# A change to a kernel

A Trainium2 kernel in Tile. Each change is traced through the code before it is run; then its result is given, and at the end why.

## The inputs

From the reference program:

~~~python
D_MODEL = 2048
BATCH = 1
SEQ = 256
DEPTH = 2
N_A_LAYERS = DEPTH // 2
N_B_LAYERS = DEPTH - N_A_LAYERS
RMS_EPS = 1e-6
ROPE_BASE = 10000.0
RET_HEADS = 8
RET_QK_DIM = D_MODEL // RET_HEADS
RET_V_DIM = 2 * D_MODEL // RET_HEADS
RET_CHUNK = 128
MLA_HEADS = D_MODEL // 128
MLA_NOPE_DIM = 128
MLA_ROPE_DIM = 64
MLA_V_DIM = 128
MLA_KV_RANK = 512
MLA_Q_RANK = 3 * MLA_KV_RANK
ATTN_BLOCK = 128
D_FF = 4 * D_MODEL
kernel_name = "yoco_retention_mla_hybrid"
_drawn_inputs = setup_inputs
def setup_inputs(seed: int = 0) -> dict:
    key = jax.random.key(seed)
    ks = jax.random.split(key, 24)
    f32 = jnp.float32
    out_gain = (2.0 * DEPTH) ** -0.5
    def w(k, shape, fan_in, gain=1.0):
        return jax.random.normal(k, shape, f32) * (gain * fan_in ** -0.5)
    def g(k, shape):
        return 1.0 + 0.02 * jax.random.normal(k, shape, f32)
    nA, nB = N_A_LAYERS, N_B_LAYERS
    ret_in_width = 2 * RET_HEADS * RET_QK_DIM + 2 * RET_HEADS * RET_V_DIM
    x = jax.random.normal(ks[0], (BATCH, SEQ, D_MODEL), f32)
    offset = jax.random.randint(ks[1], (BATCH, 1), 0, 1024, dtype=jnp.int32)
    positions = offset + jnp.arange(SEQ, dtype=jnp.int32)[None, :]
    return {
        "x": x,
        "positions": positions,
        "norm_mix": g(ks[2], (DEPTH, D_MODEL)),
        "norm_mlp": g(ks[3], (DEPTH, D_MODEL)),
        "ret_w_in": w(ks[4], (nA, D_MODEL, ret_in_width), D_MODEL),
        "ret_w_out": w(ks[5], (nA, RET_HEADS * RET_V_DIM, D_MODEL), RET_HEADS * RET_V_DIM, out_gain),
        "kv_norm_in": g(ks[6], (D_MODEL,)),
        "mla_w_kv_down": w(ks[7], (D_MODEL, MLA_KV_RANK + MLA_ROPE_DIM), D_MODEL),
        "mla_kv_norm": g(ks[8], (MLA_KV_RANK,)),
        "mla_w_kv_up": w(ks[9], (MLA_KV_RANK, MLA_HEADS * (MLA_NOPE_DIM + MLA_V_DIM)), MLA_KV_RANK),
        "mla_k_nope_norm": g(ks[10], (MLA_NOPE_DIM,)),
        "mla_k_pe_norm": g(ks[11], (MLA_ROPE_DIM,)),
        "mla_w_dq": w(ks[12], (nB, D_MODEL, MLA_Q_RANK), D_MODEL),
        "mla_q_norm": g(ks[13], (nB, MLA_Q_RANK)),
        "mla_w_uq": w(ks[14], (nB, MLA_Q_RANK, MLA_HEADS * (MLA_NOPE_DIM + MLA_ROPE_DIM)), MLA_Q_RANK),
        "mla_q_nope_norm": g(ks[15], (nB, MLA_NOPE_DIM)),
        "mla_q_pe_norm": g(ks[16], (nB, MLA_ROPE_DIM)),
        "mla_w_o": w(ks[17], (nB, MLA_HEADS * MLA_V_DIM, D_MODEL), MLA_HEADS * MLA_V_DIM, out_gain),
        "mlp_w1": w(ks[18], (DEPTH, D_MODEL, D_FF), D_MODEL),
        "mlp_w2": w(ks[19], (DEPTH, D_FF, D_MODEL), D_FF, out_gain),
    }
def setup_inputs(seed=0):
    import zlib
    import numpy as np
    out = dict(_drawn_inputs(seed))
    spreads = {}
    factors = {'norm_mix': 4.4,
     'norm_mlp': 3.551,
     'kv_norm_in': 8.0,
     'mla_kv_norm': 8.0,
     'mla_k_nope_norm': 8.0,
     'mla_k_pe_norm': 8.0,
     'mla_q_norm': 8.0,
     'mla_q_nope_norm': 8.0,
     'mla_q_pe_norm': 8.0}
    for name, (base, spread) in spreads.items():
        noise = np.random.default_rng([zlib.crc32(name.encode()), seed]).standard_normal(out[name].shape)
        drawn = base * np.exp(spread * noise) if base else spread * noise
        out[name] = jnp.asarray(drawn.astype(out[name].dtype))
    for name, factor in factors.items():
        out[name] = (out[name] * factor).astype(out[name].dtype)
    return out
~~~

## The kernel

This version passes the check below. Parts that the changes do not touch are left out, as marked.

~~~python
import itertools
import math
from contextlib import ExitStack
import numpy as np
import concourse.bass as bass
import concourse.tile as tile
from concourse import mybir
from concourse._compat import with_exitstack
F32 = mybir.dt.float32
F32R = mybir.dt.float32r
BF16 = mybir.dt.bfloat16
I32 = mybir.dt.int32
AF = mybir.ActivationFunctionType
ALU = mybir.AluOpType
AX = mybir.AxisListType
PSUM = bass.MemoryType.PSUM
P = 128
NT = 2
S = NT * P
D = 2048
KD = D // P
NB = 4
EPS = 1e-6
RH, RDK, RDV = 8, 256, 512
NOPE, ROPE, MV, KVR, QR = 128, 64, 128, 512, 1536
KV_NBS, Q_NB = (320, 256), 384
GROUPS = (4, 4, 4, 4)
SEVEN = (3, 5, 7)
PI = math.pi
G_MIX0, G_MLP0, G_KV, G_MIX1, G_MLP1 = 0, 16, 32, 48, 64
G_CKV, G_CQ, G_KN, G_QN, G_ALL = 80, 84, 96, 97, 98
C_INVR, C_INVM, C_MASK, C_ID, C_ALL = 0, 128, 160, 544, 672
MAGIC = 1.5 * 2.0**23
MAGIC_HI = 1.5 * 2.0**35
def _pi_parts():
    two_pi = 2 * PI
    c1 = round(two_pi * 2**9) / 2**9
    c2 = round((two_pi - c1) * 2**23) / 2**23
    return c1, c2, two_pi - c1 - c2
@with_exitstack
def yoco(ctx: ExitStack, tc: tile.TileContext, a):
    nc = tc.nc
    pool = ctx.enter_context(tc.tile_pool(name="sb", bufs=1))
    psum = ctx.enter_context(tc.tile_pool(name="ps", bufs=1, space=PSUM))
    def f2k(shape, name, dtype=F32):
        return pool.tile([P, *shape], dtype, tag="f2k", bufs=14, name=name)
    def small(w, name):
        return pool.tile([P, w], F32, tag="small", bufs=36, name=name)
    def shaped(t, shape):
        v = t[:, : math.prod(shape)]
        return v.rearrange("p (a b) -> p a b", a=shape[0]) if len(shape) == 2 else v
    def bank(tag, shape, name):
        t = psum.tile([P, 512], F32, tag=tag, bufs=4 if tag == "acc" else 2, name=name)
        return shaped(t, shape)
    def two_banks(name):
        return psum.tile([P, 2, 512], F32, tag="at", bufs=1, name=name)
    def act_tile(name, dtype=F32R):
        return pool.tile([P, 2, 2, S], dtype, tag="act", bufs=24, name=name)
    queue = []
    clock, count = [0], itertools.count()
    def later(n, fn):
        queue.append((clock[0] + n, next(count), fn))
    def run_first():
        i = min(range(len(queue)), key=lambda i: queue[i][:2])
        due, _, fn = queue.pop(i)
        fn()
    def tick():
        clock[0] += 1
        while queue and min(q[0] for q in queue) <= clock[0]:
            run_first()
    def need(items, n):
        while len(items) < n:
            run_first()
    gains = pool.tile([P, G_ALL], F32, name="gains")
    cst = pool.tile([P, C_ALL], F32, name="cst")
    pos_i = pool.tile([P, NT], I32, name="pos_i")
    gpe = pool.tile([P, 2 * ROPE], F32, name="gpe")
    nc.scalar.dma_start(gains, a["gains"])
    ident = cst[:, C_ID : C_ID + P]
    mask = cst[:, C_MASK : C_MASK + 3 * P]
    neg_half = pool.tile([P, 16], F32, name="neg_half")
    nc.gpsimd.memset(neg_half, -0.5)
    warm = small(1, "warm")
    nc.scalar.copy(warm, neg_half[:, 0:1])
    nc.gpsimd.dma_start(pos_i, a["pos"])
    nc.gpsimd.dma_start(cst[:, :C_MASK], a["cst"][:, :C_MASK])
    dram = ctx.enter_context(tc.tile_pool(name="dr", bufs=1, space=bass.MemoryType.DRAM))
    x_home = [[dram.tile([P, 512], F32, name=f"xh_{t}_{b}") for b in range(NB)] for t in range(NT)]
    x = [[None] * NB for t in range(NT)]
    def x_tiles(home, name, apart=0):
        def bring(b):
            both = act_tile(f"x_{name}{b}", F32)
            for t in range(NT):
                x[t][b] = both[:, t].rearrange("p i s -> p (i s)")
                nc.gpsimd.dma_start(x[t][b], home(t, b))
        for b in range(NB):
            if apart:
                later(b * apart, lambda b=b: bring(b))
            else:
                bring(b)
    def gain(col):
        return gains[:, col : col + 1]
    def rstd(total, n, w, name):
        m = small(w, f"{name}_m")
        nc.gpsimd.tensor_scalar(m, total, 1.0 / n, EPS, op0=ALU.mult, op1=ALU.add)
        r = small(w, f"{name}_r")
        nc.gpsimd.tensor_tensor(r, m, neg_half[:, :w], op=ALU.pow)
        return r
    def rstds(total, sizes, name):
        w = total.free_size()
        m, r = small(w, f"{name}_m"), small(w, f"{name}_r")
        view = m.rearrange("p (t i h) -> p t i h", t=NT, i=len(sizes))
        for i, n in enumerate(sizes):
            nc.vector.tensor_scalar(view[:, :, i], total[:, :, i], 1.0 / n, EPS, op0=ALU.mult, op1=ALU.add)
        nc.gpsimd.tensor_tensor(r, m, neg_half[:, :w], op=ALU.pow)
        return r.rearrange("p (t i h) -> p t i h", t=NT, i=len(sizes))
    def square_sum(src, acc, name):
        junk = pool.tile([P, 512], BF16, tag="junk", bufs=2, name=f"{name}_sq")
        nc.scalar.activation(junk[:, : src.free_size()], src, AF.Square, accum_out=acc)
    def split(h, l, src, scale=None):
        if scale is None:
            nc.scalar.copy(h, src)
            nc.vector.tensor_tensor(l, src, h.bitcast(F32), op=ALU.subtract)
        else:
            nc.scalar.activation(h, src, AF.Copy, scale=scale)
            nc.vector.scalar_tensor_tensor(
                l, src, scale, h.bitcast(F32), op0=ALU.mult, op1=ALU.subtract
            )
    def split_act(v, src, scales=(None, None)):
        if scales == (None, None):
            split(v[:, :, 0], v[:, :, 1], src)
        else:
            for j in range(2):
                split(v[:, j, 0], v[:, j, 1], src[:, j], scales[j])
    def transposed(srcs, name):
        tp = bank("tp", [2, S], name)
        for j in range(2):
            for t in range(NT):
                nc.tensor.transpose(tp[:, j, t * P : (t + 1) * P], srcs(t, j), ident)
        return tp
    def stream(w, chunk, cols, name, use, done=None, before=None):
        raw = pool.tile([P, 2048], F32, tag="raw", bufs=3, name=f"{name}_raw")
# ... lines 143 to 145 left out
        for half in range(2):
            wh = pool.tile([P, 1024], F32R, tag="wh", bufs=5, name=f"{name}_wh{half}")
            wl = pool.tile([P, 1024], F32R, tag="wl", bufs=5, name=f"{name}_wl{half}")
# ... lines 149 to 164 left out
        tick()
    def piece(w, chunk, acc, act, g, nk, nb, name, before=None, done=None):
        if before is None:
            need(act, 2 * g + 2)
        def use(half, wh, wl):
            for j in range(2):
                k = g * 4 + half * 2 + j
# ... lines 172 to 180 left out
        )
    def gemm_t(w, chunk0, act, nk, name, done):
        acc = accs(512, name)
        n = nk // 8
        for g in range(n):
            need(act, 4 * g + 4)
            def use(half, wh, wl):
                for j in range(4):
                    k = g * 8 + half * 4 + j
                    a = act[k // 2][:, k % 2]
                    for f in range(2):
                        cols = slice(j * 256 + f * P, j * 256 + (f + 1) * P)
                        def low():
                            nc.tensor.matmul(acc[f][:, 0:S], wl[:, cols], a[:, 0], start=False, stop=False)
                        if k > 0:
                            low()
                        nc.tensor.matmul(
                            acc[f], wh[:, cols], a.rearrange("p i s -> p (i s)"), start=k == 0, stop=k == nk - 1
                        )
                        if k == 0:
                            low()
            stream(w, chunk0 + g, 2048, f"{name}{g}", use, (lambda: done(acc)) if g == n - 1 else None)
    def quad(w, chunk, x, mm, name):
        raw = pool.tile([P, 2048], F32, tag="raw", bufs=3, name=f"{name}_raw")
        nc.sync.dma_start(raw, w[chunk])
        v, more = x
        def a(t, k):
            return [v[:, k, i, t * P : (t + 1) * P] for i in range(2)]
        def s(n):
            return [more[:, n // 2, i, n % 2 * P : (n % 2 + 1) * P] for i in range(2)]
        def parts(src, n, part):
            wh = pool.tile([P, 1024], F32R, tag="wh", bufs=5, name=f"{name}_wh{part}")
            wl = pool.tile([P, 1024], F32R, tag="wl", bufs=5, name=f"{name}_wl{part}")
            split(wh[:, : n * 512], wl[:, : n * 512], src)
            return [[i[:, j * 512 : (j + 1) * 512] for i in (wh, wl)] for j in range(n)]
        if more is None:
            b11, b22 = parts(raw[:, 0:1024], 2, 0)
            mm("c11", a(0, 0), b11)
            mm("c21", a(1, 0), b11)
            mm("c12", a(0, 1), b22)
            mm("c22", a(1, 1), b22)
            b12, b21 = parts(raw[:, 1024:], 2, 1)
            mm("c12", a(0, 0), b12)
            mm("c22", a(1, 0), b12)
            mm("c11", a(0, 1), b21)
            mm("c21", a(1, 1), b21)
            return
        b11, b22 = parts(raw[:, 0:1024], 2, 0)
        u = [pool.tile([P, 2, 512], F32, tag="us", bufs=2, name=f"{name}_u{i}") for i in range(2)]
        nc.vector.tensor_tensor(
            u[0], raw[:, 0:1024].rearrange("p (i n) -> p i n", i=2),
            raw[:, 1024:1536].unsqueeze(1).to_broadcast([P, 2, 512]), op=ALU.add,
        )
        nc.vector.tensor_tensor(u[1][:, 0], u[0][:, 0], raw[:, 512:1024], op=ALU.add)
        nc.vector.tensor_tensor(u[1][:, 1], u[1][:, 0], raw[:, 1536:], op=ALU.add)
        mm("p1", a(0, 0), b11)
        mm("c12", s(3), b22)
        (b21,) = parts(raw[:, 1536:], 1, 1)
        mm("c11", a(0, 1), b21)
        u2, u4 = parts(u[1].rearrange("p i n -> p (i n)"), 2, 2)
        mm("c21", a(1, 1), u4)
        mm("p6", s(2), u2)
        u1, u3 = parts(u[0].rearrange("p i n -> p (i n)"), 2, 3)
        mm("p5", s(1), u1)
        mm("p7", s(0), u3)
    def gemm_pair(w, chunk0, act, kinds, name, done):
        made = {}
        total, count = {}, {}
        for seven in kinds:
            for key in ("c11", "c12", "c21"):
                total[key] = total.get(key, 0) + (1 if seven else 2)
            for key in ("p1", "p5", "p6", "p7") if seven else ("c22", "c22"):
                total[key] = total.get(key, 0) + 1
        def get(key):
            if key not in made:
                if key in ("p6", "p7"):
                    both = two_banks(f"{name}_p67")
                    made["p6"], made["p7"] = both[:, 0], both[:, 1]
                else:
                    made[key] = bank("tp" if key[0] == "p" else "acc", [512], f"{name}_{key}")
            return made[key]
        def mm(key, lhs, rhs):
            dst, n = get(key), count.get(key, 0)
            count[key] = n + 1
            (ah, al), (bh, bl) = lhs, rhs
            nc.tensor.matmul(dst, ah, bh, start=n == 0, stop=False)
            nc.tensor.matmul(dst, ah, bl, start=False, stop=False)
            nc.tensor.matmul(dst, al, bh, start=False, stop=n == total[key] - 1)
        for i in range(len(kinds)):
            need(act, i + 1)
            quad(w, chunk0 + i, act[i], mm, f"{name}{i}")
            if i == len(kinds) - 1:
                queue.append((clock[0] + 1, -1, lambda: pair_out(made, name, done)))
            tick()
    def pair_out(c, name, done):
        o = {}
        for key in ("c22", "c12", "c11", "c21", "p1", "p5"):
            o[key] = f2k([512], f"{name}_{key}")
            nc.scalar.copy(o[key], c[key])
        v, u = (f2k([512], f"{name}_{i}") for i in "vu")
        nc.vector.tensor_tensor(v, c["p6"], o["p1"], op=ALU.add)
        nc.vector.tensor_tensor(u, c["p7"], v, op=ALU.add)
        def rest():
            nc.vector.tensor_tensor(v, o["p5"], v, op=ALU.subtract)
            nc.vector.tensor_tensor(o["p5"], o["p5"], u, op=ALU.subtract)
            done([[(o["c11"], o["p1"]), (o["c12"], v)], [(o["c21"], u), (o["c22"], o["p5"])]])
        later(1, rest)
    def summed(c):
        for row in c:
            for block in row:
                nc.vector.tensor_tensor(block[0], block[0], block[1], op=ALU.add)
        return [[block[0] for block in row] for row in c]
    def with_sums(blocks, name):
        blocks = blocks.rearrange("p j (t n) -> p (j t) n", t=NT)
        sums = f2k([4, P], f"{name}_sum")
        nc.vector.tensor_tensor(sums[:, 0:2], blocks[:, 0:2], blocks[:, 1:4:2], op=ALU.subtract)
        nc.vector.tensor_tensor(sums[:, 2], sums[:, 1], blocks[:, 0], op=ALU.subtract)
        nc.vector.tensor_tensor(sums[:, 3], blocks[:, 2], sums[:, 2], op=ALU.add)
        more = act_tile(f"{name}_more")
        split_act(more, sums.rearrange("p (j t) n -> p j (t n)", j=2))
        return more
    def accs(nb, name):
        return [bank("acc", [nb], f"{name}_acc{t}") for t in range(NT)]
    def gemm(w, chunk0, act, nk, nb, name, done, before=None):
        acc = accs(nb, name)
        n = nk // 4
        for g in range(n - 1):
            piece(w, chunk0 + g, acc, act, g, nk, nb, name, before)
        last_piece(w, chunk0, acc, act, nk, nb, name, done, before)
    def last_piece(w, chunk0, acc, act, nk, nb, name, done, before=None):
        g = nk // 4 - 1
        piece(w, chunk0 + g, acc, act, g, nk, nb, name, before, done)
    def gemm_blocks(w, chunk_of, act, nk, name, done):
        n = nk // 4
        first = [accs(512, f"{name}{b}") for b in range(2)]
        for b in range(2):
            for g in range(n - 1):
                piece(w, chunk_of(b) + g, first[b], act, g, nk, 512, f"{name}{b}")
        for b in range(2):
            last_piece(w, chunk_of(b), first[b], act, nk, 512, f"{name}{b}", lambda acc, b=b: done(b, acc))
        for b in range(2, NB):
            gemm(w, chunk_of(b), act, nk, 512, f"{name}{b}", lambda acc, b=b: done(b, acc))
    def x_block_t(blocks, b, g0s, outs, name, sums):
        for k2 in range(2):
# ... lines 325 to 327 left out
            for g0, out in zip(g0s, outs):
# ... lines 329 to 339 left out
                else:
                    split_act(v, tp, scales)
                    out.append((v, None))
    def x_rstd(ss, name):
        r = []
        for t in range(NT):
# ... lines 346 to 348 left out
        return r
    def add_to_x(acc, b, ss, name):
        for t in range(NT):
            for part in acc[t] if isinstance(acc[t], tuple) else (acc[t],):
                nc.vector.tensor_tensor(x[t][b], part, x[t][b], op=ALU.add)
            if ss is not None:
                square_sum(x[t][b], ss[t][:, b : b + 1], f"{name}_{t}{b}")
    def into_next(ss, g0s, outs, r, name, sums=False):
        def done(b, acc):
            add_to_x(acc, b, ss, name)
            blocks = [x[t][b] for t in range(NT)]
            for t in range(NT):
                nc.gpsimd.dma_start(x_home[t][b], blocks[t])
            later(1, lambda: x_block_t(blocks, b, g0s, outs, name, sums))
            if b == NB - 1:
                r.extend(x_rstd(ss, name))
        return done
    c1, c2, c3 = _pi_parts()
    pos_f = pool.tile([P, NT], F32, name="pos_f")
    def sincos(inv, w, name):
        n = NT * w
        def f2k(shape, name):
            return shaped(act_tile(name, F32).rearrange("p j i s -> p (j i s)"), shape)
# ... lines 372 to 385 left out
        part = f2k([2, n], f"{name}_part")
        def less(dst, src, kk, c):
            nc.gpsimd.tensor_scalar(part, kk, c, None, op0=ALU.mult)
            nc.gpsimd.tensor_tensor(dst, src, part, op=ALU.subtract)
        less(r, both, kh, c1)
        for kk, c in ((kl, c1), (kh, c2), (kl, c2), (k, c3)):
            less(r, r, kk, c)
        nc.gpsimd.tensor_scalar(r[:, 1], r[:, 1], PI / 2, None, op0=ALU.add)
        nc.gpsimd.tensor_scalar(k, r, 1 / (2 * PI), MAGIC, op0=ALU.mult, op1=ALU.add)
        nc.gpsimd.tensor_scalar(k, k, -MAGIC, None, op0=ALU.add)
        for c in (c1, c2 + c3):
            less(r, r, k, c)
        lim = 3.1415925
        nc.gpsimd.tensor_scalar(r, r, lim, -lim, op0=ALU.min, op1=ALU.max)
        def finish():
            sc = f2k([2, n], f"{name}_sc")
            nc.scalar.activation(sc, r, AF.Sin)
            return sc.rearrange("p i (t w) -> p i t w", t=NT)
        return finish
    scale = (NOPE + ROPE) ** -0.5
    rope_tab = pool.tile([P, 2, S], F32, tag="us", bufs=2, name="rope_tab")
    pe_tabs = [[pool.tile([P, 2, ROPE], F32, name=f"petab{t}{i}") for i in range(2)] for t in range(NT)]
    gqn = pool.tile([P, 1], F32, name="gqn")
    def mla_tables():
        sm = mla_sc[0]()
        for t in range(NT):
            for i, s in ((0, 1.0), (1, scale)):
                tab = pe_tabs[t][i]
                g = gpe[:, i * ROPE : (i + 1) * ROPE]
                for half in range(2):
                    cols = slice(half * 32, half * 32 + 32)
                    other = slice(32 - half * 32, 64 - half * 32)
                    nc.vector.scalar_tensor_tensor(
                        tab[:, 0, cols], sm[:, 1, t], s, g[:, cols], op0=ALU.mult, op1=ALU.mult
                    )
                    nc.vector.scalar_tensor_tensor(
                        tab[:, 1, cols], sm[:, 0, t], s * (2 * half - 1), g[:, other], op0=ALU.mult, op1=ALU.mult
                    )
    def ret_tables():
        nc.vector.tensor_copy(pos_f, pos_i)
        ret_sc.append(sincos(cst[:, C_INVR : C_INVR + 128], 128, "tr"))
    def scale_tables():
        r0.extend(x_rstd(ss0, "n0"))
        sc = ret_sc[0]()
        scaled = f2k([2, NT, P], "tr_scaled")
        for t in range(NT):
            nc.vector.tensor_scalar(scaled[:, :, t], sc[:, :, t], r0[t], None, op0=ALU.mult)
        def turn():
            nc.scalar.copy(rope_tab, transposed(lambda t, j: scaled[:, j, t], "tr_tp"))
        later(2, turn)
    act0, r0, y_act, ret_sc, mla_sc = [], [], [], [], []
    def first_inputs(c):
        t = f2k([2, S], f"x0t_{c}")
        nc.sync.dma_start(t, a["xt"][:, 2 * c : 2 * c + 2, :])
        v = act_tile(f"a0_{c}")
        split_act(v, t, [gain(G_MIX0 + 2 * c + j) for j in range(2)])
        act0.append(v)
    ss0 = [small(NB, f"ss0_{t}") for t in range(NT)]
    def x_in(t, b):
        return a["x"][t * P : (t + 1) * P, b * 512 : (b + 1) * 512]
    def load_x(b):
        for t in range(NT):
            x0 = f2k([512], f"x0_{t}{b}")
            nc.sync.dma_start(x0, x_in(t, b))
            square_sum(x0, ss0[t][:, b : b + 1], f"n0_{t}{b}")
    def start(half):
        first_inputs(half)
        if half == 3:
            ret_tables()
        if half == 7:
            nc.sync.dma_start(cst[:, C_MASK:], a["cst"][:, C_MASK:])
            nc.sync.dma_start(gpe, a["gpe"])
            for b in range(NB):
                later(1 + b, lambda b=b: load_x(b))
            later(4, scale_tables)
            later(12, lambda: mla_sc.append(sincos(cst[:, C_INVM : C_INVM + 32], 32, "tm")))
            later(20, mla_tables)
    def ret_rope(acc, out, name, wait):
        u = f2k([2, S], f"{name}_u")
        for i in range(2):
            nc.scalar.copy(u[:, i], acc[i][:, S:])
            nc.vector.tensor_tensor(u[:, i], acc[i][:, 0:S], u[:, i], op=ALU.add)
        def rotate():
            q = f2k([2, S], f"{name}_q")
            v = f2k([2, S], f"{name}_v")
            cos = rope_tab[:, 1].unsqueeze(1).to_broadcast([P, 2, S])
            nc.vector.tensor_tensor(q, u, cos, op=ALU.mult)
            for i in range(2):
                nc.vector.tensor_tensor(v[:, i], u[:, 1 - i], rope_tab[:, 0], op=ALU.mult)
            nc.vector.tensor_tensor(q[:, 0], q[:, 0], v[:, 0], op=ALU.subtract)
            nc.vector.tensor_tensor(q[:, 1], q[:, 1], v[:, 1], op=ALU.add)
            out.append(q)
        later(wait, rotate)
    def ret_scores(h, qk, out):
        dec = f2k([S], f"dec{h}")
        nc.sync.dma_start(dec, a["decay"][h])
        def go():
            q, k = qk
            sc = bank("tp", [3 * P], f"sc{h}")
            for m in range(NT):
                dst = sc[:, m * S : m * S + S - m * P]
                for j in range(2):
                    nc.tensor.matmul(dst, k[:, j, m * P : (m + 1) * P], q[:, j, m * P : S], start=j == 0, stop=j == 1)
            st = f2k([3 * P], f"st{h}")
            nc.vector.tensor_tensor(st[:, 0:S], sc[:, 0:S], dec, op=ALU.mult)
            nc.vector.tensor_tensor(st[:, S:], sc[:, S:], dec[:, 0:P], op=ALU.mult)
            sh = f2k([3 * P], f"sh{h}", F32R)
            sl = f2k([3 * P], f"sl{h}", F32R)
            split(sh, sl, st)
            out.extend((sh, sl))
        return go
    def ret_out(h, s, v, gate):
        o = two_banks(f"o{h}")
        ys = []
        for t in range(NT):
            for m in range(t + 1):
                lo = m * S + (t - m) * P
                sh, sl = (i[:, lo : lo + P] for i in s)
                vh, vl = v[m]
                nc.tensor.matmul(o[:, t], sh, vh, start=m == 0, stop=False)
                nc.tensor.matmul(o[:, t], sh, vl, start=False, stop=False)
                nc.tensor.matmul(o[:, t], sl, vh, start=False, stop=m == t)
        for t in range(NT):
            so = small(1, f"so{h}{t}")
            square_sum(o[:, t], so, f"o{h}{t}")
            ro = rstd(so, RDV, 1, f"o{h}{t}")
            y = f2k([512], f"y{h}{t}")
            nc.vector.scalar_tensor_tensor(y, o[:, t], ro, gate[t], op0=ALU.mult, op1=ALU.mult)
            ys.append(y)
        def turn():
            for k2 in range(2):
                tp = transposed(lambda t, j: ys[t][:, (2 * k2 + j) * P : (2 * k2 + j + 1) * P], f"ytp{h}{k2}")
                yt = act_tile(f"y{h}{k2}")
                split_act(yt, tp)
                y_act.append(yt)
        later(2, turn)
    for h in range(RH):
        qk, gate, v, s = [], [], [], []
        wait = 7 if h == 0 else 0
        def gated(acc, h=h, gate=gate, wait=wait):
            src = acc
            if wait:
                src = [f2k([512], f"gate_raw{t}") for t in range(NT)]
                for t in range(NT):
                    nc.scalar.copy(src[t], acc[t])
            def silu():
                for t in range(NT):
                    g = f2k([512], f"gate{h}{t}")
                    nc.scalar.activation(g, src[t], AF.Silu, scale=r0[t])
                    gate.append(g)
            later(wait, silu)
        def valued(acc, h=h, v=v, s=s, gate=gate):
            for t in range(NT):
                vh = f2k([512], f"vh{h}{t}", F32R)
                vl = f2k([512], f"vl{h}{t}", F32R)
                split(vh, vl, acc[t], r0[t])
                v.append((vh, vl))
            later(1, lambda: ret_out(h, s, v, gate))
        def keyed(acc, h=h, qk=qk, s=s, wait=wait):
            ret_rope(acc, qk, f"rk{h}", max(wait - 4, 0))
            later(max(wait - 4, 0) + 1, ret_scores(h, qk, s))
        gemm(a["ret_w_gv"], h * 4, act0, KD, 512, f"rg{h}", gated, None if h else start)
        gemm_t(
            a["ret_w_qk"], h * 2, act0, KD, f"rq{h}",
            lambda acc, h=h, qk=qk, wait=wait: ret_rope(acc, qk, f"rq{h}", max(wait - 2, 0)),
        )
        gemm_t(a["ret_w_qk"], (RH + h) * 2, act0, KD, f"rk{h}", keyed)
        gemm(a["ret_w_gv"], (RH + h) * 4, act0, KD, 512, f"rv{h}", valued)
    ss = [small(NB, f"ss1_{t}") for t in range(NT)]
    act, r = [], []
    x_tiles(x_in, "ro")
    gemm_blocks(
        a["ret_w_out"], lambda b: b * 8, y_act, 32, "ro", into_next(ss, [G_MLP0], [act], r, "n1", True)
    )
    def mlp(layer, act, r, done):
        w1, w2 = a[f"mlp_w1_{layer}"], a[f"mlp_w2_{layer}"]
        f0 = 0
        for gi, nf in enumerate(GROUPS):
            hid, blocks = [], []
            kinds = [i in SEVEN for i in range(2 * nf)]
            last = gi == len(GROUPS) - 1
            def up(c, p, hid=hid, blocks=blocks):
                need(r, NT)
                c = summed(c)
                for t in range(NT):
                    for i in range(2):
                        nc.scalar.activation(c[t][i], c[t][i], AF.Relu, scale=r[t])
                def turn(i):
                    for q in (2 * i, 2 * i + 1):
                        name = f"hid{layer}_{p}{q}"
                        tp = transposed(
                            lambda t, j: c[t][q // 2][:, (q % 2 * 2 + j) * P : (q % 2 * 2 + j + 1) * P], f"{name}_tp"
                        )
                        u = f2k([2, S], f"{name}_u")
                        nc.scalar.activation(u, tp, AF.Square)
                        v = act_tile(name)
                        split_act(v, u)
                        blocks.append((v, with_sums(u, name) if len(blocks) in SEVEN else None))
                        hid.append(v)
                later(0, lambda: turn(0))
                later(1, lambda: turn(1))
            for p in range(f0 // 2, (f0 + nf) // 2):
                gemm_pair(
                    w1, p * 8, act, [i in SEVEN for i in range(8)], f"u{layer}_{p}", lambda c, p=p, up=up: up(c, p)
                )
            if last:
                x_tiles(lambda t, b: x_home[t][b], f"mlp{layer}", 2)
            for p in range(2):
                if last and p:
                    for b in (2, 3):
                        need(hid, 2 * nf)
                        gemm(
                            a[f"mlp_w2t_{layer}"], (b - 2) * nf, hid, 4 * nf, 512, f"d{layer}_{gi}{b}",
                            lambda acc, b=b: done(b, acc),
                        )
                    continue
                def add(c, p=p, last=last):
                    for j in range(2):
                        b = 2 * p + j
                        if last:
                            later(2 * j, lambda b=b, j=j: done(b, [c[t][j] for t in range(NT)]))
                            continue
                        for t in range(NT):
                            for part in c[t][j]:
                                nc.gpsimd.dma_start(x_home[t][b], part, accum_op=ALU.add)
                gemm_pair(w2, p * 32 + 2 * f0, blocks, kinds, f"d{layer}_{gi}{p}", add)
            f0 += nf
    ss = [small(NB, f"ss2_{t}") for t in range(NT)]
    act_kv, act_q, r2 = [], [], []
    mlp(0, act, r, into_next(ss, [G_KV, G_MIX1], [act_kv, act_q], r2, "n2"))
    need(r2, 2)
    def pe_rope(dst, u, src, t, i, heads):
        def tab(j, lo, n):
            return pe_tabs[t][i][:, j, lo : lo + n].unsqueeze(1).to_broadcast([P, heads, n])
        nc.vector.tensor_tensor(dst, src, tab(0, 0, 64), op=ALU.mult)
        nc.vector.tensor_tensor(u[:, :, 0:32], src[:, :, 32:64], tab(1, 0, 32), op=ALU.mult)
        nc.vector.tensor_tensor(u[:, :, 32:64], src[:, :, 0:32], tab(1, 32, 32), op=ALU.mult)
        nc.vector.tensor_tensor(dst, dst, u, op=ALU.add)
    down = [[], []]
    sck = [small(2, f"sck{t}") for t in range(NT)]
    rc, ckv = [], []
    kpe_t = pool.tile([P, 2, S], F32R, name="kpe_t")
# ... lines 628 to 653 left out
        def turn():
            tp = transposed(lambda t, j: kps[t][:, j].rearrange("p h c -> p (h c)"), "kpe_tp")
            nc.scalar.copy(kpe_t, tp)
            for k2 in range(2):
                tp = transposed(lambda t, j: down[t][k2][:, j * P : (j + 1) * P], f"ckvtp{k2}")
                v = act_tile(f"ckv{k2}")
                split_act(v, tp, [gain(G_CKV + 2 * k2 + j) for j in range(2)])
                ckv.append(v)
# ... lines 662 to 665 left out
    cq, rq = [], []
# ... lines 667 to 677 left out
        def turn():
            for k2 in range(2):
                tp = transposed(lambda t, j: cqb[t][:, (2 * k2 + j) * P : (2 * k2 + j + 1) * P], f"cqtp{b}{k2}")
                v = act_tile(f"cq{b}{k2}")
                split_act(v, tp, [gain(G_CQ + b * 4 + 2 * k2 + j) for j in range(2)])
                cq.append(v)
# ... lines 684 to 686 left out
    k_t, v_s, vs = [], [], []
    def keyed(acc, b):
        if b % 2 == 0:
            vs.append(act_tile(f"v{b}", F32))
        vt = vs[-1][:, b % 2].rearrange("p t (h c) -> p t h c", h=2)
        v_s.append(vt)
        kr = []
        s2 = small(2 * NT, f"skn{b}").rearrange("p (t i h) -> p t i h", t=NT, i=1)
        for t in range(NT):
            src = acc[t].rearrange("p (h c) -> p h c", h=2)
            k = f2k([2, 2, NOPE], f"kn{b}{t}")
            nc.scalar.activation(k[:, 0], src[:, :, 0:NOPE], AF.Copy, scale=rc[t])
            nc.scalar.activation(vt[:, t], src[:, :, NOPE:], AF.Copy, scale=rc[t])
            nc.vector.tensor_tensor(k[:, 1], k[:, 0], k[:, 0], op=ALU.mult)
            nc.vector.reduce_sum(s2[:, t, 0], k[:, 1], axis=AX.X)
            kr.append(k)
        rn = rstds(s2, [NOPE], f"kn{b}")
        for t in range(NT):
            k = kr[t]
            nc.vector.tensor_tensor(
                k[:, 1], k[:, 0], rn[:, t, 0].unsqueeze(2).to_broadcast([P, 2, NOPE]), op=ALU.mult
            )
        def turn():
            tp = transposed(lambda t, j: kr[t][:, 1, j], f"kntp{b}")
            kt = act_tile(f"kt{b}")
            split(kt[:, 0], kt[:, 1], tp, gain(G_KN))
            k_t.append(kt)
        later(2, turn)
    for b in range(8):
        gemm(a["mla_w_kv_up"], b, ckv, 4, 512, f"ku{b}", lambda acc, b=b: keyed(acc, b))
    nc.vector.tensor_scalar(gqn, gain(G_QN), scale, None, op0=ALU.mult)
    o_act = []
    def query(acc, b):
# ... lines 720 to 746 left out
        def turn():
            tp = transposed(lambda t, j: qr[t][0][:, j, 0:NOPE], f"qntp{b}")
            raw = f2k([2, S], f"qt{b}")
            nc.scalar.activation(raw, tp, AF.Copy, scale=gqn)
            qt = [f2k([2, S], f"qt{b}{i}", F32R) for i in range(2)]
            split(qt[0], qt[1], raw)
            later(1, lambda: turn_pe(qt))
        def turn_pe(qt):
            tp = transposed(lambda t, j: qr[t][1][:, j].rearrange("p i c -> p (i c)"), f"qptp{b}")
            qpe = f2k([2, S], f"qpe{b}", F32R)
            nc.scalar.copy(qpe, tp)
            later(2, lambda: score(b, qt, qpe))
        later(3, turn)
    def score(b, qt, qpe):
        sc = two_banks(f"s{b}")
        for hh in range(2):
            for t in range(NT):
                dst = sc[:, hh, t * P : t * P + (t + 1) * P]
                qs = slice(t * P, (t + 1) * P)
                n = (t + 1) * P
                qh, ql = (i[:, hh, qs] for i in qt)
                kh, kl = (k_t[b][:, i, hh, :n] for i in range(2))
                nc.tensor.matmul(dst, qh, kh, start=True, stop=False)
                nc.tensor.matmul(dst, qh, kl, start=False, stop=False)
                nc.tensor.matmul(dst, ql, kh, start=False, stop=False)
# ... lines 772 to 794 left out
        def turn():
            pt = []
            for hh in range(2):
                tp = bank("tp", [3 * P], f"ptp{b}{hh}")
                for i, src in enumerate((p[0][:, hh], p[1][:, hh, 0:P], p[1][:, hh, P:])):
                    nc.tensor.transpose(tp[:, i * P : (i + 1) * P], src, ident)
                o = f2k([3 * P], f"pt{b}{hh}")
                nc.scalar.copy(o, tp)
                pt.append(o)
            later(2, lambda: values(b, pt))
        later(3, turn)
    def values(b, pt):
        o = bank("tp", [2, S], f"ao{b}")
        for hh in range(2):
            nc.tensor.matmul(o[:, hh], v_s[b][:, 0, hh], pt[hh][:, 0:S], start=True, stop=False)
            nc.tensor.matmul(o[:, hh, P:S], v_s[b][:, 1, hh], pt[hh][:, S:], start=False, stop=True)
        v = act_tile(f"ot{b}")
        split_act(v, o)
        o_act.append(v)
    for b in range(8):
        gemm(a["mla_w_uq"], b * 3, cq, 12, Q_NB, f"uq{b}", lambda acc, b=b: query(acc, b))
    ss = [small(NB, f"ss3_{t}") for t in range(NT)]
    act, r = [], []
    x_tiles(lambda t, b: x_home[t][b], "wo")
    gemm_blocks(a["mla_w_o"], lambda b: b * 4, o_act, KD, "wo", into_next(ss, [G_MLP1], [act], r, "n3", True))
    def finish(b, acc):
        add_to_x(acc, b, None, "")
        for t in range(NT):
            nc.sync.dma_start(a["out"][t * P : (t + 1) * P, b * 512 : (b + 1) * 512], x[t][b])
    mlp(1, act, r, finish)
    while queue:
        run_first()
def _chunks(w, nb, kb=4):
    k, n = w.shape
    w = w.reshape(k // (kb * P), kb, P, n // nb, nb).transpose(3, 0, 2, 1, 4)
    return np.ascontiguousarray(w).reshape(-1, P, kb * nb)
def _quads(w):
    k, n = w.shape
    w = w.reshape(k // 256, 2, P, n // 1024, 2, 512).transpose(3, 0, 2, 1, 4, 5)
    w = np.stack([w[:, :, :, 0, 0], w[:, :, :, 1, 1], w[:, :, :, 0, 1], w[:, :, :, 1, 0]], axis=3)
    return np.ascontiguousarray(w).reshape(-1, P, 2048)
# ... lines 836 to 842 left out
    cst = np.zeros((P, C_ALL), f)
# ... lines 844 to 852 left out
def kernel(**inputs):
    import concourse.bacc as bacc
    from concourse.bass_utils import run_bass_kernel_spmd
    g = {n: np.asarray(v) for n, v in inputs.items()}
    x = g["x"][0]
    def cols(v):
        return v.reshape(-1, P).T
    mix, mlp = g["norm_mix"], g["norm_mlp"]
    gains = np.concatenate(
        [cols(v) for v in (
            mix[0], mlp[0], g["kv_norm_in"], mix[1], mlp[1], g["mla_kv_norm"], g["mla_q_norm"][0],
            g["mla_k_nope_norm"], g["mla_q_nope_norm"][0],
        )], axis=1)
    gpe = np.concatenate([g["mla_k_pe_norm"], g["mla_q_pe_norm"][0]])
    cst, dec = _constants()
    w_in = g["ret_w_in"][0]
    arrays = {
        "x": x,
        "xt": x.T.reshape(KD, P, S).transpose(1, 0, 2),
        "pos": g["positions"].reshape(NT, P).T,
        "gains": gains,
        "gpe": np.broadcast_to(gpe, (P, 2 * ROPE)),
        "cst": cst,
        "decay": dec,
        "ret_w_qk": _chunks(w_in[:, : 2 * RH * RDK], RDK, 8),
        "ret_w_gv": _chunks(np.concatenate([w_in[:, -RH * RDV :], w_in[:, 2 * RH * RDK : -RH * RDV]], axis=1), RDV),
        "ret_w_out": _chunks(g["ret_w_out"][0], 512),
        "mla_w_kv_up": _chunks(g["mla_w_kv_up"], 512),
        "mla_w_dq": _chunks(g["mla_w_dq"][0], 512),
        "mla_w_uq": _chunks(g["mla_w_uq"][0], Q_NB),
        "mla_w_o": _chunks(g["mla_w_o"][0], 512),
    }
    down = g["mla_w_kv_down"]
    arrays["mla_w_kv_down_0"] = _chunks(np.concatenate([down[:, :256], down[:, 512:]], axis=1), KV_NBS[0])
    arrays["mla_w_kv_down_1"] = _chunks(down[:, 256:512], KV_NBS[1])
    for i in range(2):
        arrays[f"mlp_w1_{i}"] = _quads(g["mlp_w1"][i])
        arrays[f"mlp_w2_{i}"] = _quads(g["mlp_w2"][i])
        arrays[f"mlp_w2t_{i}"] = _chunks(g["mlp_w2"][i][-512 * GROUPS[-1] :, 1024:], 512)
    arrays = {n: np.ascontiguousarray(v) for n, v in arrays.items()}
    nc = bacc.Bacc("TRN2", target_bir_lowering=False, num_devices=1)
    aps = {
        n: nc.dram_tensor(f"in_{n}", v.shape, mybir.dt.from_np(v.dtype), kind="ExternalInput").ap()
        for n, v in arrays.items()
    }
    aps["out"] = nc.dram_tensor("out_0", (S, D), F32, kind="ExternalOutput").ap()
# ... lines 899 to 903 left out
~~~

## The check

Each version is built for the chip and then run in the instruction-level simulator with its race detector on. The run must end, and the outputs must be finite and agree with the reference within bounds. A version can fail by a data race, a semaphore race, a deadlock, NaN or inf, wrong values, a read of memory that it has not written, or a refusal by the build. The simulator fills memory that was never written with NaN and refuses most reads of bytes that still belong to an earlier tile. Tile gives a tile its slot at its first write; tiles of one tag take their slots in the order in which the code first writes them, while other ready work may be reordered; a deadlock over slots is found when the kernel is built.

## Change 1, to the kernel above

~~~diff
--- before.py
+++ after.py
@@ -82,22 +82,25 @@
     nc.gpsimd.memset(neg_half, -0.5)
     warm = small(1, "warm")
     nc.scalar.copy(warm, neg_half[:, 0:1])
-    nc.gpsimd.dma_start(pos_i, a["pos"])
-    nc.gpsimd.dma_start(cst[:, :C_MASK], a["cst"][:, :C_MASK])
     dram = ctx.enter_context(tc.tile_pool(name="dr", bufs=1, space=bass.MemoryType.DRAM))
     x_home = [[dram.tile([P, 512], F32, name=f"xh_{t}_{b}") for b in range(NB)] for t in range(NT)]
     x = [[None] * NB for t in range(NT)]
-    def x_tiles(home, name, apart=0):
+    def x_tiles(name):
         def bring(b):
             both = act_tile(f"x_{name}{b}", F32)
             for t in range(NT):
                 x[t][b] = both[:, t].rearrange("p i s -> p (i s)")
-                nc.gpsimd.dma_start(x[t][b], home(t, b))
+                nc.gpsimd.dma_start(x[t][b], x_home[t][b])
         for b in range(NB):
-            if apart:
-                later(b * apart, lambda b=b: bring(b))
-            else:
-                bring(b)
+            later(2 * b, lambda b=b: bring(b))
+    def to_home(c, p):
+        for j in range(2):
+            for t in range(NT):
+                for part in c[t][j]:
+                    nc.gpsimd.dma_start(x_home[t][2 * p + j], part, accum_op=ALU.add)
+    def into_x(done, c, p):
+        for j in range(2):
+            later(2 * j, lambda j=j: done(2 * p + j, [c[t][j] for t in range(NT)]))
     def gain(col):
         return gains[:, col : col + 1]
     def rstd(total, n, w, name):
@@ -115,7 +118,7 @@
         nc.gpsimd.tensor_tensor(r, m, neg_half[:, :w], op=ALU.pow)
         return r.rearrange("p (t i h) -> p t i h", t=NT, i=len(sizes))
     def square_sum(src, acc, name):
-        junk = pool.tile([P, 512], BF16, tag="junk", bufs=2, name=f"{name}_sq")
+        junk = pool.tile([P, 512], BF16, tag="junk", bufs=1, name=f"{name}_sq")
         nc.scalar.activation(junk[:, : src.free_size()], src, AF.Square, accum_out=acc)
     def split(h, l, src, scale=None):
         if scale is None:
@@ -268,7 +271,8 @@
             nc.tensor.matmul(dst, al, bh, start=False, stop=n == total[key] - 1)
         for i in range(len(kinds)):
             need(act, i + 1)
-            quad(w, chunk0 + i, act[i], mm, f"{name}{i}")
+            v, more = act[i]
+            quad(w, chunk0 + i, (v, more if kinds[i] else None), mm, f"{name}{i}")
             if i == len(kinds) - 1:
                 queue.append((clock[0] + 1, -1, lambda: pair_out(made, name, done)))
             tick()
@@ -403,7 +407,7 @@
             return sc.rearrange("p i (t w) -> p i t w", t=NT)
         return finish
     scale = (NOPE + ROPE) ** -0.5
-    rope_tab = pool.tile([P, 2, S], F32, tag="us", bufs=2, name="rope_tab")
+    rope_tab = pool.tile([P, 2, S], F32, name="rope_tab")
     pe_tabs = [[pool.tile([P, 2, ROPE], F32, name=f"petab{t}{i}") for i in range(2)] for t in range(NT)]
     gqn = pool.tile([P, 1], F32, name="gqn")
     def mla_tables():
@@ -433,13 +437,20 @@
         def turn():
             nc.scalar.copy(rope_tab, transposed(lambda t, j: scaled[:, j, t], "tr_tp"))
         later(2, turn)
-    act0, r0, y_act, ret_sc, mla_sc = [], [], [], [], []
+    act0, sums0, r0, ret_sc, mla_sc = [], [], [], [], []
     def first_inputs(c):
         t = f2k([2, S], f"x0t_{c}")
         nc.sync.dma_start(t, a["xt"][:, 2 * c : 2 * c + 2, :])
         v = act_tile(f"a0_{c}")
         split_act(v, t, [gain(G_MIX0 + 2 * c + j) for j in range(2)])
         act0.append(v)
+        sums0.append(None)
+        if c in SEVEN:
+            def sum_up():
+                for j in range(2):
+                    nc.scalar.activation(t[:, j], t[:, j], AF.Copy, scale=gain(G_MIX0 + 2 * c + j))
+                sums0[c] = with_sums(t, f"a0s_{c}")
+            later(9 + c, sum_up)
     ss0 = [small(NB, f"ss0_{t}") for t in range(NT)]
     def x_in(t, b):
         return a["x"][t * P : (t + 1) * P, b * 512 : (b + 1) * 512]
@@ -451,15 +462,20 @@
     def start(half):
         first_inputs(half)
         if half == 3:
+            nc.sync.dma_start(pos_i, a["pos"])
+            nc.sync.dma_start(cst, a["cst"])
+            nc.sync.dma_start(gpe, a["gpe"])
+        if half == 5:
             ret_tables()
         if half == 7:
-            nc.sync.dma_start(cst[:, C_MASK:], a["cst"][:, C_MASK:])
-            nc.sync.dma_start(gpe, a["gpe"])
             for b in range(NB):
-                later(1 + b, lambda b=b: load_x(b))
-            later(4, scale_tables)
+                later(2 + b, lambda b=b: load_x(b))
+            later(5, scale_tables)
             later(12, lambda: mla_sc.append(sincos(cst[:, C_INVM : C_INVM + 32], 32, "tm")))
             later(20, mla_tables)
+            for b in range(NB):
+                for t in range(NT):
+                    later(20 + b, lambda t=t, b=b: nc.gpsimd.dma_start(x_home[t][b], x_in(t, b)))
     def ret_rope(acc, out, name, wait):
         u = f2k([2, S], f"{name}_u")
         for i in range(2):
@@ -494,7 +510,7 @@
             split(sh, sl, st)
             out.extend((sh, sl))
         return go
-    def ret_out(h, s, v, gate):
+    def ret_out(h, s, v, gate, y_act):
         o = two_banks(f"o{h}")
         ys = []
         for t in range(NT):
@@ -516,47 +532,76 @@
             for k2 in range(2):
                 tp = transposed(lambda t, j: ys[t][:, (2 * k2 + j) * P : (2 * k2 + j + 1) * P], f"ytp{h}{k2}")
                 yt = act_tile(f"y{h}{k2}")
-                split_act(yt, tp)
-                y_act.append(yt)
+                more = None
+                if len(y_act) in SEVEN:
+                    u = f2k([2, S], f"yu{h}{k2}")
+                    nc.scalar.copy(u, tp)
+                    split_act(yt, u)
+                    more = with_sums(u, f"y{h}{k2}")
+                else:
+                    split_act(yt, tp)
+                y_act.append((yt, more))
         later(2, turn)
+    ss = [small(NB, f"ss1_{t}") for t in range(NT)]
+    act, r = [], []
+    halves = [[], []]
+    def ret_projected(h, qk, gate, v, s):
+        wait = 0 if h else 7
+        def keyed(acc):
+            ret_rope(acc, qk, f"rk{h}", max(wait - 4, 0))
+            later(max(wait - 4, 0) + 1, ret_scores(h, qk, s))
+        gemm_t(a["ret_w_qk"], h * 2, act0, KD, f"rq{h}", lambda acc: ret_rope(acc, qk, f"rq{h}", max(wait - 2, 0)))
+        gemm_t(a["ret_w_qk"], (RH + h) * 2, act0, KD, f"rk{h}", keyed)
+    def ret_valued(src, h, s, v, gate):
+        for t in range(NT):
+            vh = f2k([512], f"vh{h}{t}", F32R)
+            vl = f2k([512], f"vl{h}{t}", F32R)
+            split(vh, vl, src[t], r0[t])
+            v.append((vh, vl))
+        later(1, lambda: ret_out(h, s, v, gate, halves[h // 4]))
+    def ret_out_half(i):
+        w = a["ret_w_out"]
+        if i:
+            x_tiles("ro")
+        for p in range(2):
+            first = SEVEN[1:] if i and not p else SEVEN
+            def done(c, p=p):
+                into_x(into_next(ss, [G_MLP0], [act], r, "n1", True), c, p) if i else to_home(c, p)
+            gemm_pair(w, p * 16 + 8 * i, halves[i], [k in first for k in range(8)], f"ro{i}{p}", done)
     for h in range(RH):
         qk, gate, v, s = [], [], [], []
-        wait = 7 if h == 0 else 0
-        def gated(acc, h=h, gate=gate, wait=wait):
-            src = acc
-            if wait:
+        if h == 0:
+            def gated(acc, gate=gate):
                 src = [f2k([512], f"gate_raw{t}") for t in range(NT)]
                 for t in range(NT):
                     nc.scalar.copy(src[t], acc[t])
-            def silu():
-                for t in range(NT):
-                    g = f2k([512], f"gate{h}{t}")
-                    nc.scalar.activation(g, src[t], AF.Silu, scale=r0[t])
-                    gate.append(g)
-            later(wait, silu)
-        def valued(acc, h=h, v=v, s=s, gate=gate):
+                def silu():
+                    for t in range(NT):
+                        g = f2k([512], f"gate0{t}")
+                        nc.scalar.activation(g, src[t], AF.Silu, scale=r0[t])
+                        gate.append(g)
+                later(7, silu)
+            gemm(a["ret_w_gv0"], 0, act0, KD, 512, "rg0", gated, start)
+            ret_projected(h, qk, gate, v, s)
+            gemm(
+                a["ret_w_gv0"], 4, act0, KD, 512, "rv0",
+                lambda acc, v=v, s=s, gate=gate: ret_valued(acc, 0, s, v, gate),
+            )
+            continue
+        def paired(c, h=h, gate=gate, v=v, s=s):
+            c = summed(c)
             for t in range(NT):
-                vh = f2k([512], f"vh{h}{t}", F32R)
-                vl = f2k([512], f"vl{h}{t}", F32R)
-                split(vh, vl, acc[t], r0[t])
-                v.append((vh, vl))
-            later(1, lambda: ret_out(h, s, v, gate))
-        def keyed(acc, h=h, qk=qk, s=s, wait=wait):
-            ret_rope(acc, qk, f"rk{h}", max(wait - 4, 0))
-            later(max(wait - 4, 0) + 1, ret_scores(h, qk, s))
-        gemm(a["ret_w_gv"], h * 4, act0, KD, 512, f"rg{h}", gated, None if h else start)
-        gemm_t(
-            a["ret_w_qk"], h * 2, act0, KD, f"rq{h}",
-            lambda acc, h=h, qk=qk, wait=wait: ret_rope(acc, qk, f"rq{h}", max(wait - 2, 0)),
-        )
-        gemm_t(a["ret_w_qk"], (RH + h) * 2, act0, KD, f"rk{h}", keyed)
-        gemm(a["ret_w_gv"], (RH + h) * 4, act0, KD, 512, f"rv{h}", valued)
-    ss = [small(NB, f"ss1_{t}") for t in range(NT)]
-    act, r = [], []
-    x_tiles(x_in, "ro")
-    gemm_blocks(
-        a["ret_w_out"], lambda b: b * 8, y_act, 32, "ro", into_next(ss, [G_MLP0], [act], r, "n1", True)
-    )
+                nc.scalar.activation(c[t][0], c[t][0], AF.Silu, scale=r0[t])
+                gate.append(c[t][0])
+            ret_valued([c[t][1] for t in range(NT)], h, s, v, gate)
+        ret_projected(h, qk, gate, v, s)
+        if h == RH // 2:
+            ret_out_half(0)
+        need(r0, NT)
+        while None in [sums0[k] for k in SEVEN]:
+            run_first()
+        gemm_pair(a["ret_w_gv"], (h - 1) * 8, list(zip(act0, sums0)), [k in SEVEN for k in range(8)], f"rp{h}", paired)
+    ret_out_half(1)
     def mlp(layer, act, r, done):
         w1, w2 = a[f"mlp_w1_{layer}"], a[f"mlp_w2_{layer}"]
         f0 = 0
@@ -589,7 +634,7 @@
                     w1, p * 8, act, [i in SEVEN for i in range(8)], f"u{layer}_{p}", lambda c, p=p, up=up: up(c, p)
                 )
             if last:
-                x_tiles(lambda t, b: x_home[t][b], f"mlp{layer}", 2)
+                x_tiles(f"mlp{layer}")
             for p in range(2):
                 if last and p:
                     for b in (2, 3):
@@ -600,14 +645,7 @@
                         )
                     continue
                 def add(c, p=p, last=last):
-                    for j in range(2):
-                        b = 2 * p + j
-                        if last:
-                            later(2 * j, lambda b=b, j=j: done(b, [c[t][j] for t in range(NT)]))
-                            continue
-                        for t in range(NT):
-                            for part in c[t][j]:
-                                nc.gpsimd.dma_start(x_home[t][b], part, accum_op=ALU.add)
+                    into_x(done, c, p) if last else to_home(c, p)
                 gemm_pair(w2, p * 32 + 2 * f0, blocks, kinds, f"d{layer}_{gi}{p}", add)
             f0 += nf
     ss = [small(NB, f"ss2_{t}") for t in range(NT)]
@@ -750,12 +788,10 @@
             nc.scalar.activation(raw, tp, AF.Copy, scale=gqn)
             qt = [f2k([2, S], f"qt{b}{i}", F32R) for i in range(2)]
             split(qt[0], qt[1], raw)
-            later(1, lambda: turn_pe(qt))
-        def turn_pe(qt):
             tp = transposed(lambda t, j: qr[t][1][:, j].rearrange("p i c -> p (i c)"), f"qptp{b}")
             qpe = f2k([2, S], f"qpe{b}", F32R)
             nc.scalar.copy(qpe, tp)
-            later(2, lambda: score(b, qt, qpe))
+            later(3, lambda: score(b, qt, qpe))
         later(3, turn)
     def score(b, qt, qpe):
         sc = two_banks(f"s{b}")
@@ -815,7 +851,7 @@
         gemm(a["mla_w_uq"], b * 3, cq, 12, Q_NB, f"uq{b}", lambda acc, b=b: query(acc, b))
     ss = [small(NB, f"ss3_{t}") for t in range(NT)]
     act, r = [], []
-    x_tiles(lambda t, b: x_home[t][b], "wo")
+    x_tiles("wo")
     gemm_blocks(a["mla_w_o"], lambda b: b * 4, o_act, KD, "wo", into_next(ss, [G_MLP1], [act], r, "n3", True))
     def finish(b, acc):
         add_to_x(acc, b, None, "")
@@ -866,6 +902,9 @@
     gpe = np.concatenate([g["mla_k_pe_norm"], g["mla_q_pe_norm"][0]])
     cst, dec = _constants()
     w_in = g["ret_w_in"][0]
+    gv = np.stack(
+        [w_in[:, -RH * RDV :].reshape(D, RH, RDV), w_in[:, 2 * RH * RDK : -RH * RDV].reshape(D, RH, RDV)], axis=2
+    )
     arrays = {
         "x": x,
         "xt": x.T.reshape(KD, P, S).transpose(1, 0, 2),
@@ -875,8 +914,9 @@
         "cst": cst,
         "decay": dec,
         "ret_w_qk": _chunks(w_in[:, : 2 * RH * RDK], RDK, 8),
-        "ret_w_gv": _chunks(np.concatenate([w_in[:, -RH * RDV :], w_in[:, 2 * RH * RDK : -RH * RDV]], axis=1), RDV),
-        "ret_w_out": _chunks(g["ret_w_out"][0], 512),
+        "ret_w_gv0": _chunks(gv[:, 0].reshape(D, 2 * RDV), RDV),
+        "ret_w_gv": _quads(gv[:, 1:].reshape(D, (RH - 1) * 2 * RDV)),
+        "ret_w_out": _quads(g["ret_w_out"][0]),
         "mla_w_kv_up": _chunks(g["mla_w_kv_up"], 512),
         "mla_w_dq": _chunks(g["mla_w_dq"][0], 512),
         "mla_w_uq": _chunks(g["mla_w_uq"][0], Q_NB),
~~~

### Trace

1. The diff, hunk by hunk:
- Setup: `pos_i` and `cst` loads leave gpsimd. `x_tiles` always reads `x_home`, spaced by two ticks. `to_home` and `into_x` are new.
- `junk` goes from 2 buffers to 1. `rope_tab` leaves tag "us" for its own 2 KiB.
- `gemm_pair` passes `more` only where `kinds[i]` is true.
- `first_inputs` adds `sums0` for c = 3, 5, 7. `start` moves its loads and tables, and copies x into `x_home`.
- `ret_out` makes `(yt, more)` pairs in `halves`. Heads 1 to 7 use `gemm_pair` for gate and value, and the retention output uses four `gemm_pair` calls.
- `query` merges two turns. The host arrays `ret_w_gv0`, `ret_w_gv` and `ret_w_out` are repacked.

2. Does SBUF still hold everything? f2k 28672, act 98304, raw 24576, wh and wl 40960, us 8192, junk 1024: 201728 bytes. Gains 392, cst 2688, gpe 512, neg_half 64, rope_tab 2048, petabs 2048, kpe_t 2048, and pos_i, pos_f and gqn 20: 9820. The sum is 211548. `small` at width 8 adds 36 × 32 = 1152, giving 212700. The Trainium skill's SBUF page gives about 208 KiB usable, 212992 bytes. Tight, but it fits on those widths; net growth is 1024 bytes.

3. Do the weights match their indices? `gv[:, 1:]` has 7 blocks of 1024 columns, gate then value, and 8 quads each; `(h - 1) * 8` reads them, with `c[t][0]` as gate and `c[t][1]` as value. `ret_w_out` has 16 quads per 1024 columns; `p * 16 + 8 * i` matches heads 4i to 4i+3. The head 0 chunks 0 and 4 are gate and value. Consistent.

4. Do the `gemm_pair` counts hold with SEVEN[1:]? Kinds 5 and 7 are seven-products: c11 gets 6·2 + 2 = 14, c22 gets 12, p1 gets 2. `more` is None elsewhere, so `quad` takes the eight-product branch. The stop flags agree.

5. Is `x_home` written before the accumulates? `start(7)` queues full-tile copies for `later(20 + b)`, around clock 23 to 26. `to_home` first runs at head 4, and `x_tiles("ro")` later still. Writer, accumulate and read follow in traced order, so Tile's waits cover them.

6. Is `rope_tab` written before the head 0 rotations? `scale_tables` is now due at 3 + 5 = 8 and `turn` at 10. The rotations are due seven ticks after the gate's `done`. If `done` runs inside the stream at clock 3, that is 10, with earlier counts than `turn`; if it runs in the following tick, it is 11, after `turn`. The deciding lines of `stream` are left out. This remains open.

7. Is the act tag (24 slots) enough? At head 4: act0 8, sums0 3, halves[0] 8 + 3 = 11, total 22. `ret_out_half(0)` frees 11 before more y tiles come. In the second half, 11 y tiles plus 4 x tiles plus the early outputs stay below 24.

8. Can head 7's `ret_out` meet taken PSUM? Pair i=1, p=0: `rest` runs after quad 0, `ret_out` after quad 1, and its `turn` after quad 3. Quad 3 is not a seven-product here, so p1, p5 and p6/p7 open only at quad 5. That closes it for p=0.

9. What runs during pair i=1, p=1, whose kinds include 3? Call T the tick that ran the p=0 `pair_out`.
- After quad 0, T+1: `rest`, then `into_x`; `later(0)` runs `done(0)`, which queues `x_block_t` for b=0 at T+2. `done(1)` is due T+3.
- After quad 1, T+2: `x_block_t` b=0 uses "tp" banks, both free.
- After quad 2, T+3: `done(1)` queues `x_block_t` b=1 for T+4.
- Quad 3: `mm("p1", ...)` and `mm("p5", ...)` take both banks of "tp" (`bufs=2`). They stay held until `pair_out` copies them.
- After quad 3, T+4: `x_block_t` b=1 transposes into "tp". No bank is free until after quad 7.

10. Is that only a delay, or a cycle? Quads 4 to 7 need only y tiles and weights, so they can go ahead. `pair_out` then needs eight f2k tiles. Block b=1 makes output indices 2 and 3, and index 3 is a SEVEN index with `sums=True`. `with_sums` certainly writes `f2k([4, P])`, from blocks that come out of the blocked transposes. That f2k tile is traced before `o["p1"]` and `o["p5"]`, and tiles of one tag get their slots in that order. So: the sum waits for the transpose, the transpose for a "tp" bank, the bank for the copy into `o["p1"]` or `o["p5"]`, and that copy's f2k slot for the sum's first write. That is a cycle however many f2k slots are free. `x_block_t` is partly left out, but its signature carries `sums`, its outputs are `(v, more)`, and layer 0's MLP needs `more` at index 3.

11. Does the earlier code have this shape? With `last and p`, the MLP uses plain `gemm`, which opens no "tp" bank while x blocks are transposed. Its `up` turns run after quads 0 and 1, before quad 3. The shape is new.

12. Remaining places: in `query`, the two transposes use the two "tp" banks one after the other and `score` keeps its tick. `sum_up` scales `t` after its split has read it, and holds three f2k tiles until clocks 13 to 16; 14 slots bear this.

13. Weighing: the cycle over "tp" and f2k follows from printed tick numbers and is fixed at build time. The `rope_tab` order in step 6 is a lesser risk that rests on unseen lines; space is tight but appears to hold. The forecast is that the build finds a slot deadlock.

Verdict before the run: it deadlocks (chance of passing: 23 in 100).

### Result

The version deadlocked.

~~~text
DeadlockException: Deadlock detected!
Tile n1_tp10_6294 (needed by I-6295, InstMatmult from kernel.py::142) is waiting for a slot of tag 'tp' of pool 'ps' (bufs=2); all of that tag's slots are held by ro11_p1_6258, ro11_p5_6287.
Tile u0_0_c11_6502 (needed by I-6503, InstMatmult from kernel.py::269) is waiting for a slot of tag 'acc' of pool 'ps' (bufs=4); all of that tag's slots are held by ro11_c11_6105, ro11_c12_6113, ro11_c21_6109, ro11_c22_6117.
Tile u0_02_wh1_6626 (needed by I-6628, InstTensorCopy from kernel.py::125) is waiting for a slot of tag 'wh' of pool 'sb' (bufs=5); all of that tag's slots are held by u0_00_wh0_6498, u0_00_wh1_6518, u0_01_wh0_6548, u0_01_wh1_6564, u0_02_wh0_6610.
Tile u0_05_raw_6773 (needed by I-6774, InstDMACopy from kernel.py::208) is waiting for a slot of tag 'raw' of pool 'sb' (bufs=3); all of that tag's slots are held by u0_02_raw_6608, u0_03_raw_6664, u0_04_raw_6739.
If the tiles on a line above must be live at the same time, raise bufs= for their tag or give some of them another tag.
  line 939, in kernel: with tile.TileContext(nc) as tc:
~~~

## Trying a fix

Step 10 found this cycle: `n1_tp10_6294` waits while `ro11_p1_6258` and `ro11_p5_6287` hold `tp`. The `2 * j` spacing in `into_x` queues the second block's transposes behind quad 3. One tick can go; removing kind 3 from `ro11` alone would leave `u0_0` meeting block 3.

~~~diff
--- before.py
+++ after.py
@@ -101,5 +101,5 @@
     def into_x(done, c, p):
         for j in range(2):
-            later(2 * j, lambda j=j: done(2 * p + j, [c[t][j] for t in range(NT)]))
+            later(j, lambda j=j: done(2 * p + j, [c[t][j] for t in range(NT)]))
     def gain(col):
         return gains[:, col : col + 1]
~~~

`done(1)` moves to T+2 and its `x_block_t` to T+3, before quad 3 opens `p1` and `p5`. Block 3 likewise precedes quad 3 of `u0_0`, which also supplies `act[6]` in time. Both MLP layers share the spacing, but the following plain `gemm` uses only `acc`, and the act tag stays below 24. The `rope_tab` order of step 6, the tight space and the merged `query` turns remain as smaller risks. Chance of passing: 79 in 100.

The patched version read memory that it had not written, or went out of bounds.

~~~text
RuntimeError: Attempt to read data for sbuf tensor ss2_0_6494 (id: 1247) accessed memory that's potentially conflicting with
  - o21_m_2151 (line 48, id: 405)
~~~

### A second try, on top of the first

The deadlock is gone, and a fault that it hid now shows: a read of `ss2_0_6494` met bytes of the earlier `o21_m_2151`. In `ret_out_half`, `done` calls `into_next(ss, ...)` only when it runs. For p=1, `rest` is due one tick after `pair_out`, in the tick after quad 0 of `u0_0`. By then `ss` is rebound to the `ss2` tiles. Blocks 2 and 3 thus put their square sums there, and block 3's `x_rstd` reads `ss2`, whose columns 0 and 1 nobody wrote; those sums lie in `ss1`. The change set this off by deferring a call that was formerly evaluated before the rebinding. A repair can bind the `ss1` tiles when the pairs are issued. Building the callback once in `ret_out_half` also fixes `act` and `r`; the printed `mlp` calls already bind theirs early.

~~~diff
--- before.py
+++ after.py
@@ -562,4 +562,5 @@
     def ret_out_half(i):
         w = a["ret_w_out"]
+        add_block = into_next(ss, [G_MLP0], [act], r, "n1", True)
         if i:
             x_tiles("ro")
@@ -567,5 +568,5 @@
             first = SEVEN[1:] if i and not p else SEVEN
             def done(c, p=p):
-                into_x(into_next(ss, [G_MLP0], [act], r, "n1", True), c, p) if i else to_home(c, p)
+                into_x(add_block, c, p) if i else to_home(c, p)
             gemm_pair(w, p * 16 + 8 * i, halves[i], [k in first for k in range(8)], f"ro{i}{p}", done)
     for h in range(RH):
~~~

All four blocks now sum into `ss1`, and `x_rstd` for `n1` reads only written columns; `ss2` is left to the first MLP's output. Building the callback for i=0 too issues no instruction, so slots, space and tick order stay as they were. What remains is a fault further on that the aborted run could hide: the merged `query` turns, a race around the accumulates into `x_home`, or a value outside its bound. Chance of passing: 86 in 100.

The patched version passed the check.

The run confirms the two repairs together, for the check; the patched version was not run on a chip. The first hunk alone did not pass. The second was never run alone, but it leaves the `2 * j` spacing, and with it the printed deadlock, as it was. Together they cure both faults. The price is one tick of spacing between two blocks, also at the last MLP groups, which did not need it. All seven-products stay. The second cause's reading of `x_rstd` rests partly on left-out lines.

## Why change 1 failed

Two rules decide it. Tiles of one tag get their slots in code order, and a pair with seven-products holds both "tp" banks from its first such quad until its `pair_out` copies them. A transpose on "tp" must be traced before that quad if its result, or a slot queued behind it, is needed by anything up to those copies. At `u0_0` the cycle is more direct than at the last output pair: quads 6 and 7 read what block 3's transposes make, and `pair_out` comes after them. The f2k link of step 10 is not needed there.

The kernel before the change also had seven-products at quad 3 of `u0_0`. Its plain `gemm` delivered each block directly, with the transpose queued one tick later, before that quad.

The second rule is Python's: a nested function looks up an outer name when it runs. `ss` is assigned again before `mlp(0, ...)`, and the last pair hands on its blocks only inside that call. The old `gemm_blocks` call evaluated `into_next(ss, ...)` as an argument, which fixed the tiles at once.

On a chip. The build stops while the instructions are being ordered, so no program exists and nothing reaches a chip.

The trace in hindsight. Steps 9 and 10 decided the first fault: the tick count to T+4, both "tp" banks taken at quad 3, and the f2k order closing the cycle. The message prints no f2k line, so that link rests on the code.

Step 11 compared the earlier code and did not follow the new order into `u0_0`, where block 3 would come after quad 3, four ticks after the `pair_out` of `ro11`. The shorter spacing serves both sites.

No step asked which `ss` the deferred `done` would see. The build stopped before the simulator could show it, and the next run did.

Step 10 leaned on the partly omitted `x_block_t`, though the need for `more` at index 3 is printed. Step 6 rested on the omitted `stream` lines. The deadlock does not settle it, but the patched version leaves those lines and ticks unchanged and passes, so `rope_tab` is written in time. The space total in step 2 is consistent with that pass.

To carry over. When a blocked product replaces plain gemms and hands its blocks on over several ticks, count at which quad the next pair takes its extra PSUM banks, and check that each delayed transpose on that tag comes earlier if the release of those banks waits for it, through its data or through slot order on another tag. A transpose that the release does not wait for is only delayed. Repeat the count for each following pair, since a later quad may need what the transposes produce. Check too that each delayed callback still sees the tiles that its names meant when it was issued.
